# A change to a kernel

A Trainium2 kernel in raw Bass. Each change is traced through the code before it is run; then its result is given, and at the end why.

## The inputs

From the reference program:

~~~python
D_MODEL = 1024
BATCH = 1
SEQ = 256
DEPTH = 2
GRID_W = 64
CTX_LEN = 256
EPS = 1e-6
ROPE_BASE = 10000.0
F32 = jnp.float32
ML_HEADS = 4
ML_QK = 128
ML_V = 256
ML_CHUNK = 64
ML_QKW = ML_HEADS * ML_QK
ML_W = ML_HEADS * ML_V
SSD_HEADS = 16
SSD_P = 64
SSD_N = 64
SSD_GROUPS = 2
SSD_HPG = SSD_HEADS // SSD_GROUPS
SSD_CONV = 5
SSD_CHUNK = 64
SSD_W = SSD_HEADS * SSD_P
SSD_GN = SSD_GROUPS * SSD_N
SSD_XBC = SSD_W + 2 * SSD_GN
MLA_HEADS = 8
MLA_NOPE = 64
MLA_ROPE = 32
MLA_V = 64
MLA_Q_RANK = 384
MLA_KV_RANK = 256
MLA_SCALE = (MLA_NOPE + MLA_ROPE) ** -0.5
Q_BLOCK = 128
RW_HEADS = 16
RW_N = 64
RW_DECAY_RANK = 64
RW_A_RANK = 64
RW_GATE_RANK = 128
RW_W = RW_HEADS * RW_N
N_EXPERTS = 16
N_GROUPS = 4
EXPERTS_PER_GROUP = N_EXPERTS // N_GROUPS
TOP_K = 2
EXPERT_FF = 512
AB_SPLITS = (ML_QKW, ML_QKW, ML_W, ML_W, 2 * ML_HEADS, 2 * ML_HEADS, SSD_W, SSD_XBC, 2 * SSD_HEADS)
AB_IN = sum(AB_SPLITS)
AB_OUT = ML_W + SSD_W
MLA_IN = sum(MLA_SPLITS)
RW_IN = sum(RW_SPLITS)
~~~

The reference program's inputs, by name, type and shape:

~~~text
x: float32 [1, 256, 1024]
c: float32 [1, 1024]
ctx: float32 [1, 256, 1024]
c_ctx: float32 [1024]
w_mod: float32 [2, 1024, 6144]
b_mod: float32 [2, 6144]
norm_g: float32 [2, 4, 1024]
ab_w_in: float32 [1, 1024, 5424]
ab_w_out: float32 [1, 2048, 1024]
ml_i_bias: float32 [1, 2, 4]
ml_f_bias: float32 [1, 2, 4]
ml_norm: float32 [1, 1024]
ssd_conv_w: float32 [1, 5, 1280]
ssd_conv_b: float32 [1, 1280]
ssd_dt_bias: float32 [1, 2, 16]
ssd_a_log: float32 [1, 2, 16]
ssd_d: float32 [1, 16]
ssd_norm: float32 [1, 1024]
cd_w_in: float32 [1, 1024, 4128]
cd_w_out: float32 [1, 1536, 1024]
mla_qn: float32 [1, 384]
mla_w_uq: float32 [1, 384, 768]
mla_kvn: float32 [1, 256]
mla_w_ukv: float32 [1, 256, 1024]
rw_mu: float32 [1, 3456]
rw_w0: float32 [1, 2, 1024]
rw_w2: float32 [1, 2, 64, 1024]
rw_a0: float32 [1, 2, 1024]
rw_a2: float32 [1, 2, 64, 1024]
rw_g2: float32 [1, 128, 1024]
rw_kk: float32 [1, 1024]
rw_ka: float32 [1, 1024]
rw_rk: float32 [1, 16, 64]
rw_ln: float32 [1, 1024]
router_w: float32 [1024, 16]
router_bias: float32 [16]
exp_w_gate: float32 [2, 16, 1024, 512]
exp_w_up: float32 [2, 16, 1024, 512]
exp_w_down: float32 [2, 16, 512, 1024]
sh_w_gate: float32 [2, 1024, 512]
sh_w_up: float32 [2, 1024, 512]
sh_w_down: float32 [2, 512, 1024]
~~~

## The kernel

This version passes the check below. Parts that the changes do not touch are left out, as marked.

~~~python
from contextlib import ExitStack
import numpy as np
import concourse.bass as bass
from concourse import mybir
F32 = mybir.dt.float32
F32R = mybir.dt.float32r
ALU = mybir.AluOpType
ACT = mybir.ActivationFunctionType
AX = mybir.AxisListType
P = 128
D = 1024
KD = D // P
NC_, NL = 256, 256
T = NC_ + NL
# ... lines 15 to 43 left out
NVT = -(-NVEC // P)
# ... lines 45 to 48 left out
def constants():
# ... lines 50 to 73 left out
    rows = NL // 64
    ang_row = np.repeat(np.arange(rows, dtype=np.float32), 64)
    ang_col = np.tile(np.arange(64, dtype=np.float32), rows)
# ... lines 77 to 81 left out
class Steps:
    def __init__(self, known):
        self.known, self.new, self.block = known, {}, 0
    def name(self, label):
        return label if label[0] == "let go" else (self.block, label)
# ... lines 87 to 99 left out
    def wait_ge(self, sem, value):
        if sem is not None and self.waited.get(id(sem), 0) < value:
            self.waited[id(sem)] = value
            self.e.wait_ge(sem, value)
def program(nc, A, out, known):
    steps = Steps(known)
    with ExitStack() as ctx:
# ... lines 107 to 111 left out
        dve_done, pool_done = semaphore("vector_steps_done"), semaphore("gpsimd_steps_done")
# ... lines 113 to 149 left out
        with nc.sbuf_tensor("arena", [P, 35000], F32) as arena:
# ... lines 151 to 159 left out
        def region(at, *shape, rows=P):
            n = int(np.prod(shape))
            assert at + n <= 35000
            return shaped(arena[0:rows, at:at + n], shape)
# ... lines 164 to 185 left out
        for i, (key, c_) in enumerate(widest):
# ... lines 187 to 206 left out
        for n_, c_ in (("rv", C_RV), ("r", C_R)):
# ... lines 208 to 220 left out
        def stream_weights(last):
            while issued[0] <= min(last + NSLOT, len(pieces) - 1):
                i = issued[0]
                if i >= NSLOT:
                    sp.wait_ge(*at(("let go", i - NSLOT)))
# ... lines 226 to 228 left out
        def let_go(key):
            return ("let go", piece_at[key])
# ... lines 231 to 273 left out
        def mms(o, pairs, first=True, last=True):
            for n, (a, b) in enumerate(pairs):
                m = nc.tensor.matmul(o, a, b, start=first and n == 0, stop=last and n == len(pairs) - 1)
# ... lines 277 to 281 left out
        def vadd(o, a, b):
            return nc.vector.tensor_tensor(o, a, b, ALU.add)
# ... lines 284 to 292 left out
        class Norm:
            def __init__(self, tag, n, cols, dim, at_, sums, spread, rooms=4):
# ... lines 295 to 297 left out
                self.sq = region(at_, rooms, T)
                self.root = region(at_ + rooms * T, P)[:, 0:cols // 4]
# ... lines 300 to 307 left out
            def sum_quarters(self, k, quarters=range(4), first=None, last=None):
# ... lines 309 to 311 left out
                for i, q in enumerate(quarters):
# ... lines 313 to 343 left out
        def load_all():
            xin = region(0, TT, D)
            rows = region(4096, NVT, P)
# ... lines 347 to 352 left out
            def issue_small():
# ... lines 354 to 359 left out
                for n_, k_ in VEC_PARTS:
# ... lines 361 to 365 left out
                    while at < k_:
                        r = (a0 + at) % P
                        m = min(k_ - at, P - r)
                        load(nc.scalar, rows[r:r + m, (a0 + at) // P, :], src[at:at + m, :])
# ... lines 370 to 375 left out
            def pe_():
# ... lines 377 to 387 left out
                for t in range(NVT):
                    n = min(P, NVEC - t * P)
                    nc.tensor.transpose(ps[(4, 6, 7)[t]][:, 0:n], rows[0:n, t, :], ident[0:n, 0:n]).then_inc(pe_done, pe.tick(("vecT", t)))
# ... lines 391 to 438 left out
        def add_bias(l, r0, r1, dst, o):
            b0 = VEC["b_mod"] + 48 * l
            bias = vec[:, b0 + r0:b0 + r1].unsqueeze(2).to_broadcast([P, r1 - r0, 2])
            dve.step(vadd(dst, o[:, 2 * r0:2 * r1].rearrange("p (m s) -> p m s", s=2), bias))
# ... lines 443 to 449 left out
        def modulation():
            rows = region(30000, 4, 512)
            def pe_():
                row_sums(0, 0, ps[1])
                norm_u.spread_out()
                for m in range(1, 5):
                    if m < 4:
                        row_sums(0, m, ps[1 + m])
                    turn_row(0, m - 1, rows[:, m - 1], ps[0])
            def shift_job(j):
                return (j // 2, j % 2, slice(256 * (j % 2), 256 * (j % 2) + 256))
            def act_():
                norm_u.take_root()
                for m in range(4):
                    copy_row(0, m, ps[1 + m], rows[:, m])
# ... lines 465 to 530 left out
        def residual_modulated(r, v, y, a, shift, dst, c0=0, beside=None, sp_=None):
# ... lines 532 to 547 left out
            def dve_():
                r.invert()
                r.spread_landed(dve)
                for k in range(KD):
# ... lines 552 to 555 left out
                    vadd(h[:, k, c0:T], h[:, k, c0:T], y[:, k, c0:T]).then_inc(dve_done, dve.tick(("h", k)))
# ... lines 557 to 570 left out
        a_gates = region(30816, 3, T, rows=32)
        a_zero_row = region(1024, D)
        a_cb = region(9216, 2, 4, T)
        a_rows = region(30816, 7, T, rows=32)
# ... lines 575 to 617 left out
        def project_gates():
            def pe_():
                w, w_dt = weights("gates"), weights(("x", 2))
                for k in range(KD):
                    for rows, x in ((slice(0, 8), w[:, k, 0:8]), (slice(32, 40), w[:, k, 8:16]), (slice(64, 96), w_dt[:, k, 256:288])):
                        m = nc.tensor.matmul(ps[0][rows, :], x, a_u_plain[:, k, :], start=k == 0, stop=k == KD - 1)
                    m.then_inc(pe_done, pe.tick(("u used", k), *((("pg", 0), let_go("gates")) if k == KD - 1 else ())))
                for j in range(N_GATE_JOBS):
# ... lines 626 to 636 left out
                    else:
                        pe.wait_ge(*at(("w low", j)))
                        pairs = []
                        for k in range(KD):
                            pairs += three(high[:, k, :], low[:, k, :], u_high[:, k, :], u_low[:, k, :])
                        m = mms(o, pairs)
# ... lines 643 to 671 left out
            def sp_():
                load(nc.sync, a_mask, A["maskneg"])
                for i, (n_, m) in enumerate((("ml_i_bias", 8), ("ml_f_bias", 8), ("ssd_dt_bias", 32), ("ssd_a_log", 32))):
                    load(nc.sync, a_bias[0:m, i:i + 1], A[n_].rearrange("l a (h o) -> (l a h) o", o=1))
                with nc.allow_non_contiguous_dma(reason="a few words"):
                    for hf in range(2):
                        load(nc.sync, a_cols[64 * hf:64 * hf + 64, 16:24],
                             A["ssd_d"][0:1, hf::2].to_broadcast([64, 8]))
# ... lines 680 to 684 left out
        def soft(x, tmp, out, sign, tag):
# ... lines 686 to 695 left out
            dve.step(vadd(tmp[3], tmp[3], tmp[0]))
# ... lines 697 to 703 left out
        def scans(src, dst_f, dst_b, op, first):
# ... lines 705 to 708 left out
            dve.step(nc.vector.tensor_tensor_scan(dst_b[:, 0:NC_][:, ::-1], unit.to_broadcast([n, NC_]),
                                                  src[1][:, 0:NC_][:, ::-1], first, *how))
            dve.step(nc.vector.tensor_tensor_scan(dst_b[:, NC_:T][:, ::-1], unit.to_broadcast([n, NL]),
                                                  src[1][:, NC_:T][:, ::-1], dst_b[:, 0:1], *how))
# ... lines 713 to 719 left out
        def project_rest():
# ... lines 721 to 726 left out
            def mlstm_rows():
# ... lines 728 to 734 left out
                dve.step(vsub(gb, x, bb), "g rows")
                mf, mb = a_negm[:, 0], a_negm[:, 1]
                scans((gf, gb), mf, mb, ALU.max, 0.0)
                for b, m, e in ((bf, mf, 0), (bb, mb, 1)):
                    dve.step(vadd(tmp[0], b, m))
                    dve.step(nc.vector.tensor_scalar(a_em[:, e], tmp[0], -87.0, None, ALU.max), ("m", e))
                dve.step(nc.vector.tensor_scalar(a_negm, a_negm, -1.0, None, ALU.mult))
            def ssd_rows():
# ... lines 743 to 747 left out
                dve.step(nc.vector.tensor_copy(dt_rows, dt), "B rows")
# ... lines 749 to 771 left out
            def turn_rows():
                pe.wait_ge(*at("g rows"))
                pe.wait_ge(*at("B rows"))
                pe.wait_ge(*at("em rows"))
                for d, g in enumerate((gf, gb)):
# ... lines 777 to 780 left out
                for i, r in enumerate((a_brow[:, 0], a_brow[:, 1], dt_rows)):
# ... lines 782 to 786 left out
            def pe_():
                for j, (key, f) in enumerate(jobs):
# ... lines 789 to 791 left out
                    if key[0] == "v":
                        for tt in range(TT):
# ... lines 794 to 796 left out
                            c, pairs = slice(tt * P, tt * P + P), []
                            for k in range(2):
                                pairs += three(u_high[:, 2 * f + k, c], u_low[:, 2 * f + k, c], high[:, k, :], low[:, k, :])
                            m = mms(ps[t % 5], pairs, f == 0, f == 3)
# ... lines 801 to 804 left out
                    else:
                        if j >= 5:
                            pe.wait_ge(*at(("pr", "read", j - 5)))
                        pairs = []
                        for k in range(KD):
                            pairs += three(high[:, k, :], low[:, k, :], u_high[:, k, :], u_low[:, k, :])
                        mms(ps[j % 5], pairs).then_inc(pe_done, pe.tick(("pr", j), ("used", J)))
# ... lines 812 to 821 left out
            def act_():
# ... lines 823 to 839 left out
                for j, (key, f) in enumerate(jobs):
                    if j == 4:
                        for e in range(2):
                            act.wait_ge(*at(("m", e)))
                            nc.scalar.activation(a_em[:, e], a_em[:, e], ACT.Exp, scale=-1.0).then_inc(act_done, act.tick("em rows"))
# ... lines 845 to 884 left out
        def mlstm():
# ... lines 886 to 888 left out
            def head(it):
                return divmod(it, 2)
# ... lines 891 to 896 left out
            def token_tile(it, t):
                hd, _ = head(it)
                return a_h[:, t, hd * MLV:(hd + 1) * MLV]
            def pe_():
# ... lines 901 to 908 left out
                def exponents(it):
                    hd, d = head(it)
# ... lines 911 to 918 left out
                for it in range(n):
                    hd, d = head(it)
# ... lines 921 to 924 left out
                    for i, t in enumerate(tile_order[d]):
                        pe.wait_ge(*at(("tile out", 4 * it + i - 3)))
                        of = sources(d, t)
                        for k, s in enumerate(of):
# ... lines 929 to 932 left out
            def act_():
                def exponentials_row(it, i):
                    hd, d = head(it)
# ... lines 936 to 941 left out
                for it in range(n):
                    hd, d = head(it)
                    for i, t in enumerate(tile_order[d]):
                        if it + 1 < n:
                            exponentials_row(it + 1, i)
                        at_ = 4 * it + i
                        if d == 0:
                            act.wait_ge(*at(("inv", at_)))
                            nc.scalar.activation(token_tile(it, t), tile_bank(it, i)[:, 0:MLV], ACT.Copy, scale=head_inv[:, at_:at_ + 1]).then_inc(
                                act_done, act.tick(("tile out", at_)))
                        else:
                            act.wait_ge(*at(("tile out", at_)))
                            act.wait_ge(*at(("head square", TT * hd + i - 2)))
                            nc.scalar.activation(scratch[:, 256 * (i % 2):256 * (i % 2) + MLV], token_tile(it, t), ACT.Square,
                                                 accum_out=head_sums[:, TT * hd + t:TT * hd + t + 1]).then_inc(
                                act_done, act.tick(("head square", TT * hd + i)))
            def dve_():
                def mask(it):
# ... lines 960 to 962 left out
                    vadd(ps[4], ps[3], a_mask[:, it % 2]).then_inc(dve_done, dve.tick(("masked", it)))
                def weights_row(it, i):
                    hd, d = head(it)
# ... lines 966 to 971 left out
                def finish_tile(it, i):
                    hd, d = head(it)
                    t, at_ = tile_order[d][i], 4 * it + i
                    dve.wait_ge(*at(("num", it, i)))
                    inv, den = head_inv[:, at_:at_ + 1], tile_bank(it, i)[:, MLV:MLV + 1]
                    dve.step(nc.vector.tensor_tensor(inv, c_em[:, d, t, d * MLH + hd:d * MLH + hd + 1], den, ALU.max))
                    dve.step(nc.vector.scalar_tensor_tensor(inv, den, -1.0, inv, ALU.mult, ALU.max))
                    dve.step(nc.vector.reciprocal(inv, inv), ("inv", at_))
                    if d == 1:
                        o = token_tile(it, t)
                        dve.wait_ge(*at(("tile out", 4 * (it - 1) + t)))
                        nc.vector.scalar_tensor_tensor(o, tile_bank(it, i)[:, 0:MLV], inv, o, ALU.mult, ALU.add).then_inc(
                            dve_done, dve.tick(("tile out", at_)))
# ... lines 985 to 1001 left out
        def mlstm_out():
# ... lines 1003 to 1018 left out
            def act_():
                nc.scalar.activation(head_sums, head_sums, ACT.Sqrt, bias=epsc[:], scale=1.0 / MLV).then_inc(act_done, act.tick("head roots"))
                act.wait_ge(*at("head inverses"))
# ... lines 1022 to 1025 left out
            def dve_():
                dve.wait_ge(*at("head roots"))
                dve.step(nc.vector.reciprocal(head_sums, head_sums), "head inverses")
# ... lines 1029 to 1073 left out
        def ssd():
            n = 2 * SSH
            weights_of = [a_e[:, 0], a_e[:, 1], region(14336, 4, T)]
            def head(it):
                hd, d = divmod(it, 2)
                return hd, d, hd // 2, hd % 2
            def pe_():
                def expo(it):
                    hd, d, _, _ = head(it)
# ... lines 1083 to 1091 left out
                for it in range(n):
                    hd, d, p, hf = head(it)
                    if it + 2 < n:
                        expo(it + 2)
                    if hf == 0 and d == 0 and p >= 2:
                        pe.wait_ge(*at(("y read", p - 2)))
                    o = ps[4 + p % 2][64 * hf:64 * hf + 64]
                    for k, (s, spans) in enumerate(SPAN[d]):
                        pe.wait_ge(*at(("W", it, s)))
                        for i, (c0, c1) in enumerate(spans):
# ... lines 1102 to 1105 left out
            def act_():
                for it in range(n):
                    hd, d, _, _ = head(it)
# ... lines 1109 to 1114 left out
            def dve_():
                def mask(it):
# ... lines 1117 to 1120 left out
                    vadd(masked[:, it % 2], ps[it % 4], a_mask[:, it % 2]).then_inc(dve_done, dve.tick(("masked", it)))
                mask(0)
                for it in range(n):
                    hd, d, p, hf = head(it)
# ... lines 1125 to 1184 left out
        def out_projection(l, mix, kt, c0, y, w_at, norm_y):
# ... lines 1186 to 1191 left out
            def pe_():
                for t in range(16):
                    j, q = divmod(t, 4)
                    pe.wait_ge(*at(("w low", t)))
                    for f in range(2):
                        c = slice(f * P, (f + 1) * P)
                        pairs = []
                        for k in range(kq):
                            pe.wait_ge(*at(("mix low", q * kq + k)))
                            pairs += three(w_high[:, t % 2, k, c], w_low[:, t % 2, k, c], mix_high[:, q * kq + k, :], mix_low[:, q * kq + k, :])
                        m = mms(ps[2 * j + f][:, 0:n], pairs, q == 0, q == 3)
# ... lines 1203 to 1288 left out
        def moe_block(l, c0, next_norm=None):
# ... lines 1290 to 1321 left out
            def sp_():
# ... lines 1323 to 1326 left out
                def load_half(i, h, expert, **how):
                    p, k = i % 3, slice(4 * h, 4 * h + 4)
                    for w, name in enumerate(("exp_w_gate", "exp_w_up")):
                        rows = A[name][l, bass.ds(expert, 1) if i else slice(0, 1)].rearrange("o (p h k) n -> p (o h) (k n)", p=P, h=2)
                        nc.sync.dma_start(expert_weights(p, w)[:, k, :].rearrange("p (h k) n -> p h (k n)", h=1), rows[:, h:h + 1, :],
# ... lines 1332 to 1341 left out
                for k in range(2):
                    sp.wait_ge(*at(("let go", piece_at[("sh", l, k)])))
                load_half(2, 0, third)
                load_half(2, 1, third)
                sp.wait_ge(*at(("let go", piece_at[("sh", l, 2)])))
# ... lines 1347 to 1372 left out
            def pe_():
# ... lines 1374 to 1436 left out
                for t in range(nt if l == 0 else 0):
                    pe.wait_ge(*at(("y scaled", t)))
                    for k in range(KD):
                        at_ = 256 * (k % 2) + P * (t % 2)
                        m = nc.tensor.transpose(ps[4 * (t // 2) + k // 2][:, at_:at_ + P], m_ysh[:, t, k * P:(k + 1) * P], ident[:])
# ... lines 1442 to 1573 left out
            def rank_of(x, out, a, tag):
# ... lines 1575 to 1581 left out
                dve.step(vadd(g_, g_, e_))
                dve.step(v.tensor_reduce(out, g_, AX.X, ALU.add))
            def route_masks():
                v = nc.vector
                dve.wait_ge(*at("affinities"))
                dve.step(vadd(flat16[sel], flat16[aff], m_bias.unsqueeze(1).to_broadcast([P, nt, NE])))
# ... lines 1588 to 1600 left out
            def route_slots():
# ... lines 1602 to 1611 left out
                dve.step(vadd(upto, upto, number))
# ... lines 1613 to 1731 left out
        b_att, b_y = b_mix[:, 0:4, :], b_mix[:, 4:12, :]
# ... lines 1733 to 1742 left out
        lat = slice(NC_, T)
# ... lines 1744 to 1746 left out
        def project_mla():
# ... lines 1748 to 1780 left out
            def dve_():
# ... lines 1782 to 1787 left out
                nc.vector.tensor_copy(n_kr[r, 0, 0:NC_], ps[5][r, 0:NC_]).then_inc(dve_done, dve.tick())
                vmul(n_kr[r, 0, lat], ps[5][r, lat], b_rope[r, 0, :]).then_inc(dve_done, dve.tick())
                dve.step(vmul(n_kr[r, 1, lat], ps[5][r2, lat], b_rope[r2, 1, :]))
                vadd(n_kr[r, 0, lat], n_kr[r, 0, lat], n_kr[r, 1, lat]).then_inc(dve_done, dve.tick())
# ... lines 1792 to 1816 left out
        def attention_heads():
# ... lines 1818 to 1836 left out
            def dve_():
                one = nc.vector.scalar_tensor_tensor
                for hd in range(AH):
# ... lines 1840 to 1844 left out
                    vadd(n_qh[r, hd, :], n_qh[r, hd, :], t).then_inc(dve_done, dve.tick())
            def act_():
                for hd in range(AH):
                    act.wait_ge(*at(("k", hd // 2)))
                    rows = slice(64 * (hd % 2), 64 * (hd % 2) + 64)
                    nc.scalar.activation(n_kh[0:64, hd, :], ps[4 + hd // 2 % 2][rows, :], ACT.Copy).then_inc(act_done, act.tick(("k read", hd)))
# ... lines 1851 to 1932 left out
        def project_rwkv():
# ... lines 1934 to 1950 left out
            def spread_keys(k0):
                pe.wait_ge(*at("kinv"))
                for hf in range(2):
                    for k in range(k0, k0 + 4):
                        q = 32 * (k % 4)
                        pe.wait_ge(*at(("kn", k - 4)))
                        r = q + 2 * (k // 4) + hf
                        m = nc.tensor.matmul(ps[3 + k % 4][64 * hf:64 * hf + 64, :], ident[q:q + 32, r:r + 1].to_broadcast([32, 64]),
                                             root[q:q + 32, :], start=True, stop=True, tile_position=(q, 64 * hf))
                m.then_inc(pe_done, pe.tick(*[("kspread", k) for k in range(k0, k0 + 4)]))
            def pe_():
                for j, (_, _, dst, _) in enumerate(jobs):
# ... lines 1963 to 1965 left out
                    pairs = []
                    for k in range(KD):
                        pairs += three(w_high[j % 2][:, k, :], w_low[j % 2][:, k, :], um_high[k][:, c0:T], um_low[:, k, c0:T])
                    mms(ps[j % 3][:, c0:T], pairs).then_inc(pe_done, pe.tick(("rw", j)))
# ... lines 1970 to 1982 left out
            def pool_():
# ... lines 1984 to 1988 left out
                for j, (key, f, _, _) in enumerate(jobs):
# ... lines 1990 to 1992 left out
                nc.gpsimd.memset(st[1]["S"], 0.0).then_inc(pool_done, pool.tick())
                pool.wait_ge(*at(("rw", last_job)))
                nc.gpsimd.memset(b_y, 0.0).then_inc(pool_done, pool.tick())
                nc.gpsimd.memset(st[0]["S"], 0.0).then_inc(pool_done, pool.tick())
            def act_():
# ... lines 1998 to 2004 left out
                for j, (_, _, dst, _) in enumerate(jobs):
# ... lines 2006 to 2022 left out
            def dve_():
                for i, x in enumerate(("rw_w0", "rw_a0")):
# ... lines 2025 to 2027 left out
                for j, (_, _, dst, m) in enumerate(jobs):
# ... lines 2029 to 2033 left out
                    dve.step(vadd(t, x[:, :, 0:256], x[:, :, 2:258]))
# ... lines 2035 to 2045 left out
                stream_weights(piece_at[("r", 1)] - NSLOT)
                sp.wait_ge(*at(let_go(("r", 0))))
                load(nc.sync, b_w2, A["rw_w2"].rearrange("l a r n -> (l a r) n"))
                load(nc.sync, b_a2, A["rw_a2"].rearrange("l a r n -> (l a r) n"))
                sp.wait_ge(*at(("rw", last_job)))
                load(nc.sync, b_restart, A["restart"])
            block(pe_, act_, dve_, pool_, sp_)
        def spread_heads(o, k, rows):
            for hf in range(2):
                m = nc.tensor.matmul(o[64 * hf:64 * hf + 64, :], ident[0:16, 2 * k + hf:2 * k + hf + 1].to_broadcast([16, 64]), rows,
                                     start=True, stop=True)
            return m
        def make_pick(pick):
            nc.gpsimd.memset(pick, 0.0).then_inc(pool_done, pool.tick("pick cleared"))
            pool.wait_ge(*at("pick cleared"))
            nc.gpsimd.tensor_copy(pick[:, 14:16], blockones[:, 0:P:64]).then_inc(pool_done, pool.tick("pick"))
        def staging(d):
            def at(i):
                a = 512 * i
                flat = arena[:, 24064 + a:24064 + a + 8 * L] if d == 0 else ringflat[:, a:a + 8 * L]
                return flat.rearrange("p (h t) -> p h t", t=L)
            s = {n_: at(i) for i, n_ in enumerate(
                ("a0", "a1", "r0", "r1", "vt", "Ot", "RB", "RK", "D", "Dt", "D2", "D2t", "T", "S", "A", "t", "Pinv", "AK", "bt", "kt"))}
            s.update(b=s["A"], k=s["t"])
            s.update(D4=s["D"], D4t=s["Dt"], D8t=s["D2t"], N=s["D"], V1=s["D2"], V2=s["D2t"], V3=s["Dt"], U=s["D2t"])
            s["W"] = (scratch[:] if d == 0 else arena[:, 0:512]).rearrange("p (h t) -> p h t", t=L)
            place = {n_: i for i, n_ in enumerate(("a0", "a1", "r0", "r1", "vt", "Ot", "RB", "RK", "D", "Dt", "D2", "D2t", "T", "S", "A"))}
            def beside(x, y):
                a, b = 512 * place[x], 512 * place[y]
                flat = arena[:, 24064 + a:] if d == 0 else ringflat[:, a:]
                return flat[:, 0:2 * (b - a)].rearrange("p (s h t) -> p h s t", s=2, t=L) if b - a == 512 else \
                    flat[:, 0:2 * (b - a)].rearrange("p (s x) -> p s x", s=2)[:, :, 0:512].rearrange("p s (h t) -> p h s t", t=L)
            s["T D2"] = beside("D2", "T")
            s["S b"] = beside("S", "A")
            s["a0 r0"], s["a1 r1"] = beside("a0", "r0"), beside("a1", "r1")
            flat = arena[:, 34304 + 16 * d:34320 + 16 * d]
# ... lines 2082 to 2088 stand in the diff
            next_seg, j = front or (None, None)
            now = [dict(s, a=s[f"a{n % 2}"], r=s[f"r{n % 2}"], **{"a r": s[f"a{n % 2} r{n % 2}"]}, end=s[f"end{n % 2}"], sw=s[f"a{1 - n % 2}"], G=s[f"r{1 - n % 2}"],
                        Pexc=s[f"a{1 - n % 2}"], Pinc=s[f"r{1 - n % 2}"], next_a=s[f"a{1 - n % 2}"], next_r=s[f"r{1 - n % 2}"],
                        next_end=s[f"end{1 - n % 2}"]) for s in st]
            bank_no = {}
            def at_(label):
                return at((n,) + label)
            def at_last(label):
                return at((n - 1,) + label)
            def view(d, n_):
                i, side = bank_no[n_]
                if side is None:
                    return ps[4 * d + i].rearrange("p (h t) -> p h t", t=L)
                pair = banks[:, 4 * d + i:4 * d + i + 2, :].rearrange("p b (h s t) -> p (b h) s t", s=2, t=L)
                return pair if side == 2 else pair[:, :, side, :]
            def first_column(seg, j, d):
                return seg * 256 + (j * L if d == 0 else 192 - j * L)
            def chunk(x, seg, j, d, base=0):
                c = first_column(seg, j, d) - base
                return x[:, :, c:c + L]
            def half(d, hf, n_):
                x = hf if d == 0 or n_ in natural else 1 - hf
                return slice(64 * x, 64 * x + 64)
            def pe_round():
                def take_bank(n_):
                    bank_no[n_] = banks_taken[0] % 4, None
                    banks_taken[0] += 1
                def take_pair(n_, left, right):
                    if banks_taken[0] % 4 == 3:
                        banks_taken[0] += 1
                    i = banks_taken[0] % 4
                    banks_taken[0] += 2
                    bank_no[n_], bank_no[left], bank_no[right] = (i, 2), (i, 0), (i, 1)
                def bank_free(n_, d, *users):
                    i, side = bank_no[n_]
                    for b in (i, i + 1) if side == 2 else (i,):
                        for m, user in bank_user[d].get(b, ()):
                            pe.wait_ge(*at((m, user + " read", d)))
                        bank_user[d][b] = tuple((n, u) for u in users or (n_,))
                def head(n_, pairs, d, p, hf):
                    for q, (a, b) in enumerate(pairs):
                        rows = half(d, hf, a)
                        m = nc.tensor.matmul(view(d, n_)[half(d, hf, n_), p, :], now[d][a][rows, p, :], now[d][b][rows, p, :],
                                             start=q == 0, stop=q == len(pairs) - 1)
                    return m
# ... lines 2134 to 2141 stand in the diff
                        for d, hf in four:
                            rows = half(d, hf, a)
                            m = nc.tensor.matmul(view(d, n_)[half(d, hf, left), p, :, :], now[d][a][rows, p, :], now[d][b][rows, p, :, :],
                                                 start=True, stop=True)
                    m.then_inc(pe_done, pe.tick(*[(n, x + " product", d) for x in (left, right) for d in range(2)]))
                def each_wide(n_, a, b, left, right, d):
                    for p in range(8):
                        for hf in range(2):
                            rows = half(d, hf, a)
                            m = nc.tensor.matmul(view(d, n_)[half(d, hf, left), p, :, :], now[d][a][rows, p, :], now[d][b][rows, p, :, :],
                                                 start=True, stop=True)
                    m.then_inc(pe_done, pe.tick((n, left + " product", d), (n, right + " product", d)))
                def each(n_, pairs, d):
                    for p in range(8):
                        for hf in range(2):
                            m = head(n_, pairs, d, p, hf)
                    m.then_inc(pe_done, pe.tick((n, n_ + " product", d)))
                def turned(n_, x):
                    for p in range(8):
                        for d, hf in four:
                            rows = slice(64 * hf, 64 * hf + 64)
                            m = nc.tensor.matmul(view(d, n_)[half(d, hf, n_), p, :], x[d][rows, p, :], ident[rows, rows], start=True, stop=True)
                    m.then_inc(pe_done, pe.tick((n, n_ + " product", 0), (n, n_ + " product", 1)))
                def low_rank(n_, w, x):
                    for p in range(8):
                        for d, hf in ((0, 0), (1, 1), (0, 1), (1, 0)):
                            rows, c = slice(64 * d, 64 * d + 64), first_column(next_seg, j, d)
                            m = nc.tensor.matmul(view(d, n_)[64 * hf:64 * hf + 64, p, :], w[rows, p * P + 64 * hf:p * P + 64 * hf + 64],
                                                 x[rows, c:c + L], start=True, stop=True)
                    m.then_inc(pe_done, pe.tick((n, n_ + " product", 0), (n, n_ + " product", 1)))
                def ready(n_, d, *labels):
                    bank_free(n_, d)
                    for label in labels:
                        pe.wait_ge(*at_((label, d)))
                if main:
                    take_bank("X")
                    for d in range(2):
                        bank_free("X", d)
                        pe.wait_ge(*at_last(("a", d)))
                        pe.wait_ge(*at_last(("b", d)))
                    both("X", [("b", "a")])
                    take_bank("bt")
                    for d in range(2):
                        bank_free("bt", d)
                    turned("bt", [s["b"] for s in st])
                    take_pair("W1 Xt", "W1", "Xt")
                    for d in range(2):
                        bank_free("W1 Xt", d, "W1", "Xt")
                        pe.wait_ge(*at_last(("S", d)))
                    both_wide("W1 Xt", "a", "S b", "W1", "Xt")
                    take_bank("kt")
                    for d in range(2):
                        bank_free("kt", d)
                        pe.wait_ge(*at_last(("k", d)))
                    turned("kt", [s["k"] for s in st])
                    if seg == 1:
                        take_pair("AK RK", "AK", "RK")
                        for d in range(2):
                            bank_free("AK RK", d, "AK", "RK")
                            pe.wait_ge(*at_last(("r", d)))
                        both_wide("AK RK", "k", "a r", "AK", "RK")
                    else:
                        take_bank("AK")
                        for d in range(2):
                            bank_free("AK", d)
                        both("AK", [("k", "a")])
                    take_bank("D2")
                    for d in range(2):
                        ready("D2", d, "D", "Dt")
                        each("D2", [("Dt", "D")], d)
                    take_bank("D2t")
                    for d in range(2):
                        ready("D2t", d)
                        each("D2t", [("D", "Dt")], d)
                if front:
                    take_bank("z")
                    for d in range(2):
                        bank_free("z", d)
                    low_rank("z", b_w2, b_tw)
                if seg == 1:
                    take_bank("RB")
                    for d in range(2):
                        bank_free("RB", d)
                        pe.wait_ge(*at_last(("r", d)))
                    both("RB", [("b", "r")])
                if main:
                    take_pair("D4 T2", "D4", "T2")
                    for d in range(2):
                        bank_free("D4 T2", d, "D4", "T2")
                        for label in ("T1", "D2", "D2t"):
                            pe.wait_ge(*at_((label, d)))
                        each_wide("D4 T2", "D2t", "T D2", "D4", "T2", d)
                    take_bank("D4t")
                    for d in range(2):
                        ready("D4t", d)
                        each("D4t", [("D2", "D2t")], d)
                    take_bank("vt")
                    for d in range(2):
                        bank_free("vt", d)
                    turned("vt", [chunk(b_v, seg, i, d) for d in range(2)])
                    take_bank("T4")
                    for d in range(2):
                        ready("T4", d, "T2", "D4t")
                        each("T4", [("D4t", "T")], d)
                    take_bank("D8t")
                    for d in range(2):
                        ready("D8t", d, "D4")
                        each("D8t", [("D4", "D4t")], d)
                if front:
                    take_bank("za")
                    for d in range(2):
                        bank_free("za", d)
                    low_rank("za", b_a2, b_al)
                if main:
                    take_bank("W")
                    for d in range(2):
                        ready("W", d, "AK", "vt")
                        each("W", [("AK", "vt")], d)
                    take_bank("T8")
                    for d in range(2):
                        ready("T8", d, "T4", "D8t")
                        each("T8", [("D8t", "T")], d)
                    take_bank("N")
                    for d in range(2):
                        ready("N", d, "T8", "Ot")
                        each("N", [("Ot", "T")], d)
                    take_bank("V1")
# ... lines 2269 to 2295 stand in the diff
                def copied(n_, d):
                    act.wait_ge(*at_((n_ + " product", d)))
                    nc.scalar.activation(now[d]["W" if n_ == "W1" else n_], view(d, n_), ACT.Copy).then_inc(
                        act_done, act.tick((n, n_, d), (n, n_ + " read", d)))
                def squashed(n_, d, dst, label, i):
                    x = now[d][dst]
                    act.wait_ge(*at_((n_ + " product", d)))
                    for p in range(8):
                        m = nc.scalar.activation(x[:, p, :], view(d, n_)[:, p, :], ACT.Tanh, scale=0.5,
                                                 bias=half_bias[:, i, 8 * d + p:8 * d + p + 1])
                    m.then_inc(act_done, act.tick((n, n_ + " read", d), (n, "tanh " + n_, d)))
                    act.wait_ge(*at_(("tanh " + n_, d)))
                    fn(d, label, x, x, scale=0.5, bias=0.5)
                def decays(d):
                    s = now[d]
                    act.wait_ge(*at_(("G-sw", d)))
                    fn(d, "Pinv", s["Pinv"], s["G"], ACT.Exp, scale=LWC)
                    fn(d, "Pinc", s["Pinc"], s["G"], ACT.Exp, scale=-LWC)
                    fn(d, "Pexc", s["Pexc"], s["Pexc"], ACT.Exp, scale=-LWC)
                if main:
                    for d in range(2):
                        copied("bt", d)
                    copied("W1", 1)
                    act.wait_ge(*at_(("Xt read", 0)))
                    copied("W1", 0)
                    for d in range(2):
                        copied("kt", d)
                    for d in range(2):
                        copied("D2", d)
                    for d in range(2):
                        copied("D2t", d)
                if front:
                    for d in range(2):
                        squashed("z", d, "sw", "sw", 0)
                if main:
                    for d in range(2):
                        act.wait_ge(*at_(("T2 read", d)))
# ... lines 2333 to 2335 left out
                    for d in range(2):
                        copied("vt", d)
# ... lines 2338 to 2342 left out
                if front:
                    decays(1)
                    for d in range(2):
                        squashed("za", d, "A", "A", 1)
# ... lines 2347 to 2350 left out
            def dve_round():
                v = nc.vector
                def go(ins, d, *names):
                    dve.step(ins, *[(n, n_, d) for n_ in names])
                def mask(d, k):
                    return b_rmask[:, d, k, :].unsqueeze(1).to_broadcast([P, 8, L])
                def masked(n_, source, d, k, *names):
                    dve.wait_ge(*at_((source + " product", d)))
                    go(vmul(now[d][n_], view(d, source), mask(d, k)), d, n_, *names)
                def scan_decay(d):
                    s = now[d]
                    dve.wait_ge(*at_(("sw", d)))
# ... lines 2363 to 2366 left out
                    go(v.tensor_tensor_scan(flat[0], flat[1], flat[2], 0.0, ALU.mult, ALU.add), d, "G")
                    go(vsub(s["Pexc"], s["G"], s["sw"]), d, "G-sw")
                def add_power(n_, d):
                    s = now[d]
                    dve.wait_ge(*at_((n_ + " product", d)))
                    go(vadd(s["T"], s["T"], view(d, n_)), d, n_, n_ + " read")
                def substituted(n_, d):
                    s = now[d]
                    dve.wait_ge(*at_(("V1", d)))
                    dve.wait_ge(*at_((n_ + " product", d)))
                    go(vadd(s[n_], view(d, n_), s["V1"]), d, n_, n_ + " read")
                if main:
                    for d in range(2):
                        masked("D", "X", d, 2, "X read")
                    for d in range(2):
                        if d:
                            dve.wait_ge(*at_(("W1 read", d)))
                        masked("Dt", "Xt", d, 4)
                        masked("Ot", "Xt", d, 5, "Xt read")
                    for d in range(2):
                        masked("AK", "AK", d, 0, "AK read")
                        if seg == 1:
                            masked("RK", "RK", d, 1, "RK read")
                    for d in range(2):
                        go(vadd(now[d]["T"], now[d]["D"], stackid[:].unsqueeze(1).to_broadcast([P, 8, L])), d, "T1")
                    if seg == 1:
                        for d in range(2):
                            masked("RB", "RB", d, 1, "RB read")
                    for d in range(2):
                        add_power("T2", d)
                if front:
                    for d in range(2):
                        scan_decay(d)
                if main:
                    for d in range(2):
                        add_power("T4", d)
                    for d in range(2):
                        s = now[d]
                        dve.wait_ge(*at_(("W1", d)))
                        dve.wait_ge(*at_(("W product", d)))
                        go(vadd(s["W"], s["W"], view(d, "W")), d, "W", "W read")
                    for d in range(2):
                        add_power("T8", d)
                if front:
                    for d in range(2):
                        s = now[d]
                        dve.wait_ge(*at_(("Pexc", d)))
                        go(v.scalar_tensor_tensor(s["next_a"], s["Pexc"], -1.0, chunk(b_kk, next_seg, j, d), ALU.mult, ALU.mult), d, "a")
                        go(v.tensor_copy(s["next_end"], s["Pinc"][:, :, (L - 1) * (1 - d)]), d, "end")
                    for d in range(2):
                        s = now[d]
                        dve.wait_ge(*at_(("A kk", d)))
                        go(vmul(s["b"], s["A"], s["Pinv"]), d, "b")
                if main:
# ... lines 2421 to 2431 stand in the diff
                        if next_seg == 1:
                            go(vmul(s["next_r"], s["Pinc"], chunk(b_r, 1, j, d, NC_)), d, "r")
                    for d in range(2):
                        s = now[d]
                        dve.wait_ge(*at_(("t k", d)))
                        go(vmul(s["k"], s["t"], s["Pinv"]), d, "k")
                if main:
                    for d in range(2):
                        s = now[d]
                        end = s["end"].unsqueeze(2).to_broadcast([P, 8, L])
                        dve.wait_ge(*at_(("S product", d)))
                        go(vadd(s["S"], s["S"], view(d, "S")), d, "S read")
                        go(vmul(s["S"], s["S"], end), d, "S")
                    if seg == 1:
                        for d in range(2):
                            dve.wait_ge(*at_(("Y product", d)))
                            y = chunk(b_y, 1, i, d, NC_)
                            go(vadd(y, y, view(d, "Y")), d, "Y read")
            def pool_round():
                def go(ins, d, label):
                    pool.step(ins, (n, label, d))
                def across(x):
                    return x.unsqueeze(2).to_broadcast([P, 8, L])
                g = nc.gpsimd.tensor_tensor
                ka = vec[:, VEC["rw_ka"]:VEC["rw_ka"] + 8]
                if main:
                    pool.wait_ge(*at_(("RK product" if seg == 1 else "AK product", 1)))
                for d in range(2):
                    pool.wait_ge(*at_(("A", d)))
                    go(g(now[d]["t"], now[d]["A"], across(ka), ALU.mult), d, "A ka")
                    go(g(now[d]["A"], now[d]["A"], chunk(b_kk, next_seg, j, d), ALU.mult), d, "A kk")
                for d in range(2):
                    t = now[d]["t"]
                    go(g(t, t, across(ka1), ALU.add), d, "t")
                    go(g(t, t, chunk(b_k, next_seg, j, d), ALU.mult), d, "t k")
            return pe_round, act_round, dve_round, pool_round if front else None
        def rwkv_chunks():
            chunks = [(seg, j) for seg in range(2) for j in range(NC_ // L)]
# ... lines 2470 to 2485 left out
        def rwkv_out():
            asum, bonus, sq = (region(24064 + 2048 * i, KD, NL) for i in range(3))
            root, pick = region(30208, NL, rows=16), region(30464, 30)
# ... lines 2489 to 2510 left out
            def act_():
                for f in range(KD):
                    nc.scalar.activation(sq[:, f, :], b_y[:, f, :], ACT.Square).then_inc(act_done, act.tick(("y square", f)))
# ... lines 2514 to 2521 left out
            def dve_():
# ... lines 2523 to 2526 left out
                for f in range(KD):
                    a = asum[:, f, :]
                    dve.wait_ge(*at(("rate", 2 * f + 1)))
                    dve.step(vadd(a, a, bonus[:, f, :]))
# ... lines 2531 to 2533 left out
                for f in range(KD):
                    dve.wait_ge(*at(("ro", f)))
                    dve.step(vmul(bonus[:, f, :], b_v[:, f, lat], ps[f % 3][:, 0:NL]))
                    dve.step(one(b_y[:, f, :], b_y[:, f, :], col("rw_ln", f), ps[f % 3][:, NL:T], ALU.mult, ALU.mult), ("normed", f))
                    dve.step(vadd(b_y[:, f, :], b_y[:, f, :], bonus[:, f, :]))
                    dve.wait_ge(*at(("gate", f)))
                    vmul(b_y[:, f, :], b_y[:, f, :], ps[3 + f % 3][:, 0:NL]).then_inc(dve_done, dve.tick(("gated", f)))
# ... lines 2541 to 2573 left out
        out_projection_whole(1, b_mix, 12, NC_, b_out, norm_y1)
        residual_modulated(norm_y1, Norm("v", KD, NL, D, 12288, 5, 6), b_out, 1, 24, m_v, NC_, None, router_tables)
        moe_block(1, NC_)
# ... lines 2577 to 2596 left out
~~~

## The check

Each version is built for the chip and then run in the instruction-level simulator with its race detector on. The run must end, and the outputs must be finite and agree with the reference within bounds. A version can fail by a data race, a semaphore race, a deadlock, NaN or inf, wrong values, a read of memory that it has not written, or a refusal by the build. The simulator fills memory that was never written with NaN and refuses most reads of bytes that still belong to an earlier tile.

## Change 1, to the kernel above

~~~diff
--- before.py
+++ after.py
@@ -2082,7 +2082,7 @@
             s["end0"], s["end1"] = flat[:, 0:8], flat[:, 8:16]
             return s
         st = [staging(0), staging(1)]
-        natural = ("a", "b", "k", "r", "S", "Y1", "Y", "z", "za")
+        natural = ("a", "b", "k", "r", "S", "Y", "z", "za")
         banks_taken, bank_user = [0], [{}, {}]
         def rwkv_round(n, main, front):
             seg, i = main or (None, None)
@@ -2134,8 +2134,11 @@
                 four = (0, 0), (1, 1), (0, 1), (1, 0)
                 def both(n_, pairs):
                     for p in range(8):
-                        for d, hf in four:
-                            m = head(n_, pairs, d, p, hf)
+                        for q, (a, b) in enumerate(pairs):
+                            for d, hf in four:
+                                rows = half(d, hf, a)
+                                m = nc.tensor.matmul(view(d, n_)[half(d, hf, n_), p, :], now[d][a][rows, p, :], now[d][b][rows, p, :],
+                                                     start=q == 0, stop=q == len(pairs) - 1)
                     m.then_inc(pe_done, pe.tick((n, n_ + " product", 0), (n, n_ + " product", 1)))
                 def both_wide(n_, a, b, left, right):
                     for p in range(8):
@@ -2269,27 +2272,22 @@
                     for d in range(2):
                         ready("V1", d, "W")
                         each("V1", [("T", "W")], d)
-                if seg == 1:
-                    take_bank("Y1")
-                    for d in range(2):
-                        bank_free("Y1", d)
-                    both("Y1", [("S", "r")])
                 if main:
                     for one, x, ready_ in (("V2", "V1", ("V1", "N")), ("V3", "V2", ("V2",)), ("U", "V3", ("V3",))):
                         take_bank(one)
                         for d in range(2):
                             ready(one, d, *ready_)
                             each(one, [("N", x)], d)
+                if seg == 1:
+                    take_bank("Y")
+                    for d in range(2):
+                        ready("Y", d, "RB", "RK")
+                    both("Y", [("S", "r"), ("U", "RB"), ("vt", "RK")])
                 if main:
                     take_bank("S")
                     for d in range(2):
                         ready("S", d, "U", "bt", "kt")
                     both("S", [("bt", "U"), ("kt", "vt")])
-                if seg == 1:
-                    take_bank("Y")
-                    for d in range(2):
-                        ready("Y", d, "RB", "RK")
-                    both("Y", [("U", "RB"), ("vt", "RK")])
             def act_round():
                 def fn(d, label, o, x, f=ACT.Copy, **kw):
                     nc.scalar.activation(o, x, f, **kw).then_inc(act_done, act.tick((n, label, d)))
@@ -2421,11 +2419,6 @@
                     for n_ in ("V2", "V3", "U"):
                         for d in range(2):
                             substituted(n_, d)
-                if seg == 1:
-                    for d in range(2):
-                        dve.wait_ge(*at_(("Y1 product", d)))
-                        y = chunk(b_y, 1, i, d, NC_)
-                        go(vadd(y, y, view(d, "Y1")), d, "Y1 read")
                 if front:
                     for d in range(2):
                         s = now[d]
~~~

### Trace

1. The hunks in order.
- `natural` loses `"Y1"`; it steers `half()` for that name only.
- `both` now runs `q` outside the `four` (d, hf) loop and issues its matmuls itself. This affects X, AK, RB, S and Y, with `start`/`stop` per `q`.
- `pe_round`: the Y1 block goes, with its bank, its `bank_free` and its product tick. The Y block moves from after the S block to before it, and gains the pair `("S", "r")`. The S block is otherwise unchanged.
- `dve_round`: the Y1 wait, the add into `b_y` and the label `"Y1 read"` go.

2. `natural`. Does anything still use the name Y1? The printed PE and DVE uses are both deleted. The waits for `"Y1 read"` came only from `bank_user`, which is filled by `bank_free` at run time, and Y1 no longer enters it. This closes.

3. `both`, accumulation bits. Could the interleaved `start=q == 0` erase an open partial sum? Take Y, p=0, q=0. The outputs are:
- (0,0): bank i, partitions 0-63.
- (1,1): bank 4+i, partitions 64-127.
- (0,1): bank i, partitions 64-127.
- (1,0): bank 4+i, partitions 0-63.

These are four distinct bank × quadrant sets. The Trainium skill's PSUM page says that a first matmul clears bits over the whole bank in the quadrants it writes. None of the four touches another's quadrants. At q=1 and q=2 each adds to its own. At p=1 the bits are cleared again, but the data of p=0 is finished and stays. For S the outputs are natural too, with the same four places. For single-pair names (X, AK, RB) the order is as before. The bits close.

4. `both`, row tiles. In Y the pair ("S","r") is natural, so for d=1, hf=1 the operand rows are 64-127 and the output partitions 64-127. The next pair ("U","RB") has U not natural, so the rows are 0-63 with the same output partitions 64-127 in bank 4+i. One bank × quadrant now receives writes from two row tiles. The old Y group used U and vt, both not natural, so a single row tile. The TensorE queue starts and completes matmuls in program order, but different row tiles may overlap in the array, and the PSUM page says such writes into one bank × quadrant can collide. Three matmuls lie between the two, at 64 columns each. Whether that spacing suffices is not settled by anything printed, so this stays a possible fault.

5. Bank rotation. Does dropping Y1 lead to a cycle? Lines 2470 to 2485 are left out; assume round 0 is front only and rounds 1 to 8 take the chunks in order.
- Round 0: z 0, za 1, leaving 2.
- Round 1 (seg 0) leaves 3, and rounds 2 to 4 leave 3.
- Round 5: X 3, bt 0, W1/Xt 1,2, kt 3, AK/RK 0,1, D2 2, D2t 3, z 0, RB 1, D4/T2 2,3, D4t 0, vt 1, T4 2, D8t 3, za 0, W 1, T8 2, N 3, V1 0, V2 1, V3 2, U 3, Y 0, S 1, leaving 2.

For the moved blocks: V2 waits for the read of W, V3 for T8, U for N, Y for V1, S for V2. Each is a read that comes before the work in hand.
- Round 6: X 2 (V3 read), bt 3 (U read), W1/Xt 0,1 (Y and S reads, both at the end of DVE round 5, after issued products), kt 2 (X read). AK/RK would start at 3, so it skips to 0,1, and the rest matches round 5.
- Round 8 without front: RB 0, D4/T2 1,2, and so on to Y 2 (V1 read), S 3 (V2 read).

No wait points forward; no deadlock is seen.

6. Y's new operands S and r. Who writes them, and is the write ordered? S is written by DVE in the previous round, and `pe.wait_ge(*at_last(("S", d)))` precedes `both_wide("W1 Xt", ...)`. r is covered by `at_last(("r", d))` before AK RK. Does a write come too soon? DVE changes S only after `("S product", d)`, which ticks after Y in PE order, and matmuls complete in order. The buffer of r is next written in round n+1 by the scan into `G`, after DVE round n has ended on `("Y product", d)`. Both close.

7. Y's operands RB, RK and vt. RB and RK are waited for by `ready("Y", d, "RB", "RK")`. vt was waited for by `ready("W", d, "AK", "vt")`. These close.

8. Y's operand U. Who orders its read? The writer is DVE: `go(vadd(s[n_], view(d, n_), s["V1"]), d, n_, n_ + " read")` with n_ = "U", label `(n, "U", d)`. The buffer is `U=s["D2t"]`, the same bytes as V2.
   Before the change PE ran S first: `ready("S", d, "U", "bt", "kt")` waited for U, and Y inherited that wait. Now the PE sequence is:
   - U block: `ready(one, d, *ready_)` waits for V3, then `each("U", [("N", "V3")], d)` ticks `"U product"`.
   - Y block: `ready("Y", d, "RB", "RK")`, then matmuls on ("S","r"), and on ("U","RB") at p=0, q=1.
   - S block: only here is U waited for.

   Could another wait cover it? The bank wait of Y is the read of V1 (bank 0 in rounds 5 to 7, bank 2 in round 8). V1 is read before V2, V3 and U exist. RB and RK are DVE labels from the start of the round; their counts lie below the V3 count PE has already met. The U add has a higher count than V3's, and it cannot start before PE's own `"U product"` completes. Only four (S, r) matmuls of 64 columns stand between that product of d=1 and the first read of U. Nothing orders the DVE write of U against the PE read.

9. Consequence in round 5, the first with seg 1: PE reads the D2t bytes while DVE is due to write them. If the read is early it takes V2 in place of U, so the values would be wrong as well. The race is on SBUF bytes and holds for both d, in all four seg 1 rounds.

10. DVE side. The Y1 add is gone and Y is now the full sum. DVE waits S product, then Y product, both issued with no dependence on one another's read, since they lie in different banks. This closes.

11. Weighing. The missing wait for U before Y is met on every schedule in round 5, and the race detector should report it before outputs are compared. The row-tile overlap of step 4 is only possible, and would fall under the same letter. Wrong values would be the later symptom. The forecast is a data race between the DVE write of U and PE's Y matmul.

Verdict before the run: it fails with a data race (chance of passing: 3 in 100).

### Result

The version failed with a data race.

~~~text
RaceCondition: Single-core race (core 0)
READ(arena) without proper synchronization with prior op WRITE(arena) which is DVE instruction #1267, but this READ is only synchronized with DVE instructions through #1266.
Prior Instruction I-21698 : DVE TensorTensor wait:S[tensor_steps_done]>=840 out=[dt.float32@arena_set+29696:[[35000, 128], [1, 512]]] in=[dt.float32@banks_set+1536:[[4096, 128], [1, 512]], dt.float32@arena_set+29184:[[35000, 128], [1, 512]]] op=AluOpType.add  update:S[vector_steps_done]++1
Current Instruction I-17563 :  PE Matmult out=[dt.float32@banks_set:[[4096, 64], [1, 64]]] in=[dt.float32@arena_set+27136:[[35000, 64], [1, 64]], dt.float32@arena_set+29696:[[35000, 64], [1, 64]]] start_tensor_calc=False stop_tensor_calc=False tile_size=(64, 64) tile_position=(0, 0) 
~~~

## Trying a fix

Step 8 found it: arena 29696 is 24064 + 11 * 512, the d=0 `U`/`D2t` bytes. DVE #1267 writes them from bank 3; PE's `("U", "RB")` matmul into bank 0 is covered only through #1266. Y must wait for `"U"` itself, as S does.

~~~diff
--- before.py
+++ after.py
@@ -2282,5 +2282,5 @@
                     take_bank("Y")
                     for d in range(2):
-                        ready("Y", d, "RB", "RK")
+                        ready("Y", d, "RB", "RK", "U")
                     both("Y", [("S", "r"), ("U", "RB"), ("vt", "RK")])
                 if main:
~~~

`ready` now waits for `(n, "U", d)` on both d before any Y matmul, so the DVE add precedes the read. That add needs only PE's earlier `"U product"` and work ahead of Y, so no cycle appears; no bank or count changes. The remaining risk is step 4: for d=1 the pair `("S", "r")` and the later pairs use different row tiles into one bank and quadrant. The first race may have hidden a complaint about that. Chance of passing: 77 in 100.

The patched version failed with a data race.

~~~text
PsumBankConflict: PSUM bank conflict (core 0): PE WRITE(banks) and the earlier PE WRITE(banks) both use PSUM bank 4, partitions 64-95, and nothing orders them: the earlier instruction is PE instruction #9689 and engine PE is only synchronized with PE instructions through #9687. PSUM collision: two Tensor Engine matmuls from different row tiles (stationary operands at SBUF partitions 64 and 0, tiling mode 64x64) write the same PSUM bank quadrant (partitions 64-127 and 64-127) without ordering. The PE array runs different row tiles of one tiling mode concurrently; on trn2 this is NRT error 1004 (PSUM_COLLISION) at 4 or more fp32 columns per matmul and silently wrong sums at 1-2 columns. Order the two with a semaphore wait, or put them on different banks. (neuron-cc's scheduler fences such pairs, in a pass concourse does not run; Tile serializes the accesses to each PSUM bank.)
[cut]
~~~

### A second try, on top of the first

The first race is gone and a second fault shows, the one step 4 held possible; the message's tail is cut. It names two PE writes to bank 4, partitions 64-95, with stationary operands at 64 and 0, PE #9689 being ordered only through #9687. In round 5 the d=1 Y bank is 4 + 0. For hf=1 the natural `("S", "r")` reads rows 64-127 and `("U", "RB")` rows 0-63, both into output rows 64-127. The added pair in `both("Y", ...)` brings this. From `("vt", "RK")` of one p to `("S", "r")` of the next it recurs. A repair must order every change of row tile. A completion wait at the change does so; reversing the pairs for odd p leaves one change per p and keeps the single bank.

~~~diff
--- before.py
+++ after.py
@@ -2135,5 +2135,9 @@
                 def both(n_, pairs):
                     for p in range(8):
-                        for q, (a, b) in enumerate(pairs):
+                        order = pairs[::-1] if p % 2 else pairs
+                        for q, (a, b) in enumerate(order):
+                            if q and (a in natural) != (order[q - 1][0] in natural):
+                                m.then_inc(pe_done, pe.tick((n, n_ + " turn", p)))
+                                pe.wait_ge(*at_((n_ + " turn", p)))
                             for d, hf in four:
                                 rows = half(d, hf, a)
~~~

Even p run S, then U and vt; odd p run vt and U, then S. So neighbouring p meet on one row tile, and the eight waits per Y order each change. Each wait counts an increment on a matmul already issued, so it cannot deadlock. `start` and `stop` still follow q, so each partial sum closes before the next p clears bits. S has no change of tile and only sums in another order. The risk is how left-out code treats PE waiting on its own count. Chance of passing: 86 in 100.

The patched version passed the check.

The run confirms that both faults are gone and that PE may wait on its own count; the patched version was not run on a chip. The patch cures them and keeps the single Y bank. Each "turn" wait also holds back d=0, which has no change of row tile. "A repair must order every change of row tile" is too strong: the message also allows different banks.

## Why change 1 failed

Two rules decide the case. Engines run in parallel and only a semaphore orders them, as the Trainium skill's overview says. Before the change `ready("S", d, "U", "bt", "kt")` stood ahead of Y, and PE's own order carried that wait to Y's read of U. After the change nothing carried it, and on a chip PE could read V2's bytes in place of U.

The second rule is from the skill's PSUM page: two TensorE writes from different row tiles of one tiling mode into one bank × quadrant can collide unless they are ordered. Queue order is not enough, because such matmuls may overlap in the array, and matmuls of the same tiling mode lying between them are no fence. Before the change S·r had the bank of Y1 to itself, and `("U", "RB")` with `("vt", "RK")` stayed on one row tile per output quadrant. A chip could be harmed here too: the skill gives error 1004 at 4 or more fp32 columns per matmul, and these have 64.

The trace in hindsight. Steps 4 and 8 decided it, and both hold. Step 8's missing wait for U gave the first message. Step 4's doubt about row tiles was a real second fault, which the first race hid and the second run showed; the three matmuls between the two writes did not suffice. Step 11 weighed that overlap as only possible. The first message bears out step 5's bank for Y at d=0, and the second names bank 4, the d=1 counterpart; the bank plan still rests on an assumed round order, since the chunk loop is left out.

To carry over. When a block of matmuls is moved ahead of another on the same queue, list each operand it reads and find the wait that covered it; a wait issued by the block it used to follow no longer protects it. When products are merged into one accumulation, check also that each bank × quadrant is written from one row tile, or order every change of row tile of one tiling mode with a completion wait or an explicit drain.
